# Two-layer transformer trunk with four attention groups and gated feed-forward

A Trainium2 kernel in Tile, and a series of changes to it. Each change is traced through the code, then its result is given.

The kernel keeps the residual in eight SBUF tiles `X` and streams all weights from one flat DRAM tensor, unit by unit, in the order that `upos` counts, through three `raw` slots. ScalarE and VectorE split each unit into a float32r high part `wh` and a low part `wl`, and TensorE sums the products in PSUM: two-bank tiles in `accp` and one-bank tiles in `attp`. Each layer runs four attention groups, an output projection and a feed-forward in eleven groups of 512 hidden columns; gate groups after the first use `ProjSW`, which forms a 2x2 block product from seven products in PSUM. Semaphores and slots are derived from the tile accesses, so what the code must get right is unit order, start flags and slot counts.

## The inputs

The reference program's inputs, by name, type and shape:

~~~text
x: float32 [1, 256, 2048]
attn_norm: float32 [2, 2048]
w_in: float32 [2, 2048, 5700]
mla_q_norm: float32 [2, 512]
w_uq: float32 [2, 512, 768]
mla_kv_norm: float32 [2, 512]
w_ukv: float32 [2, 512, 1024]
fox_forget_bias: float32 [2, 4]
group_norm: float32 [2, 2048]
w_out: float32 [2, 2048, 2048]
ffn_norm: float32 [2, 2048]
w_gate: float32 [2, 2048, 5632]
w_up: float32 [2, 2048, 5632]
w_down: float32 [2, 5632, 2048]
final_norm: float32 [2048]
~~~

## The kernel

This version passes the check below.

~~~python
from contextlib import ExitStack
import numpy as np
import concourse.bass as bass
import concourse.tile as tile
from concourse import mybir
from concourse._compat import with_exitstack
F32 = mybir.dt.float32
F32R = mybir.dt.float32r
AF = mybir.ActivationFunctionType
OP = mybir.AluOpType
AX = mybir.AxisListType
D = 2048
S = 256
DEPTH = 2
KT = D // 128
GW = 512
HID = 5632
FT_ = HID // 128
EPS = 1e-6
NEG = -1e30
LNEXP = "natural_log_exp_and_others"
SC_A = 192 ** -0.5
SC = 128 ** -0.5
LINE = 8
RAW_B, W_B, H_B, Q_B4, T2, SG = 3, 6, 7, 8, 3, 3
NG = HID // 512
GAP_X, GAP_W, GAP_H, GAP_Q = 1, 3, 1, 1
Q_LAT, KV_LAT, K_ROPE = 0, 512, 1024
Q_B, K_B, V_B = 1088, 1600, 2112
Q_C, K_C, V_C, F_C = 2624, 3136, 3648, 4160
Q_D, K_D, V_D = 4164, 4676, 5188
SM_ATT, SM_FFN, SM_GRP, SM_QN, SM_KVN, SM_FB = 0, 16, 32, 48, 52, 56
SM_L = 57
SM_FIN = SM_L * DEPTH
SM_N = SM_FIN + 16
C_ONE, C_SEL, C_TRI, C_ID = 0, 128, 134, 262
C_COS, C_SIN, C_PCOS, C_PSIN = 390, 646, 902, 1158
C_MASK, C_MB, C_MD = 1414, 1798, 2182
C_N = 2566
C_EARLY = C_TRI
def make_consts():
    c = np.zeros((128, C_N), np.float32)
    q = np.arange(128)[:, None]
    k = np.arange(256)[None, :]
    def qk(f):
        return np.concatenate([f(q, k[:, :128]), f(q + 128, k)], 1)
    c[:, C_MASK:C_MASK + 384] = qk(lambda i, j: np.where(j <= i, 0.0, NEG))
    def mult(i, j):
        n = np.zeros(np.broadcast(i, j).shape)
        for window, dil in ((128, 1), (512, 4), (2048, 16)):
            n += (i >= j) & ((i - j) % dil == 0) & (i - j <= window)
        return np.where(n > 0, np.log(np.maximum(n, 1.0)), NEG)
    c[:, C_MB:C_MB + 384] = qk(mult)
    kk = np.arange(128)[:, None]
    qq = np.arange(256)[None, :]
    c[:, C_MD:C_MD + 256] = np.where(kk < qq, 0.0, NEG)
    c[:, C_MD + 256:C_MD + 384] = np.where(kk + 128 < qq[:, 128:], 0.0, NEG)
    pos = np.arange(256, dtype=np.float32)
    p = np.arange(128)
    for dim, oc, os_ in ((128, C_COS, C_SIN), (64, C_PCOS, C_PSIN)):
        half = dim // 2
        inv = np.power(np.float32(10000.0),
                       -np.arange(0, dim, 2, dtype=np.float32) / np.float32(dim)).astype(np.float32)
        ang = (pos[None, :] * inv[p % half][:, None]).astype(np.float32)
        c[:, oc:oc + 256] = np.cos(ang)
        c[:, os_:os_ + 256] = np.sin(ang) * np.where(p % dim < half, 1.0, -1.0)[:, None]
    c[:, C_TRI:C_TRI + 128] = (np.arange(128)[:, None] >= np.arange(128)[None, :])
    c[:, C_ONE:C_ONE + 128] = 1.0
    c[:, C_ID:C_ID + 128] = np.eye(128)
    for h in range(4):
        c[64 + h, C_SEL + h] = 1.0
    c[0, C_SEL + 4] = 1.0
    return c
def unit(m, k0, kk, c0, cols):
    b = np.zeros((kk * 128, cols), np.float32)
    part = m[k0 * 128:(k0 + kk) * 128, c0:c0 + cols]
    b[:, :part.shape[1]] = part
    return b.reshape(kk, 128, cols).transpose(1, 0, 2).reshape(128, kk * cols)
def pair_units(m, c0):
    return [unit(m, 0, 8, c0, 256), unit(m, 8, 8, c0, 256)]
def quad_units(m, c0):
    return [unit(m, 4 * i, 4, c0, 512) for i in range(4)]
def quarters(m, k0, c0):
    w = m[k0 * 128:(k0 + 4) * 128, c0:c0 + 512].reshape(2, 2, 128, 2, 256)
    q = np.stack([w[:, 0, :, 0], w[:, 1, :, 1], w[:, 1, :, 0], w[:, 0, :, 1]], 1)
    return q.transpose(2, 0, 1, 3).reshape(128, 2048)
def down_after(g):
    if g < 2:
        return []
    if g == NG - 1:
        return [(g // 2 - 1, range(8))]
    return [(g // 2 - 1, range(4) if g % 2 == 0 else range(4, 8))]
def pack_weights(w_in, w_uq, w_ukv, w_out, w_gate, w_up, w_down):
    us = []
    for l in range(DEPTH):
        m = w_in[l]
        us += quad_units(m, Q_LAT) + quad_units(m, KV_LAT)
        misc = np.zeros((D, 128), np.float32)
        misc[:, :64] = m[:, K_ROPE:K_ROPE + 64]
        misc[:, 64:68] = m[:, F_C:F_C + 4]
        us.append(unit(misc, 0, 16, 0, 128))
        def qkv(q0, k0, v0):
            r = []
            for c0 in (q0, q0 + 256, k0, k0 + 256):
                r += pair_units(m, c0)
            return r + quad_units(m, v0)
        us += qkv(Q_B, K_B, V_B)
        uq = w_uq[l].reshape(512, 4, 192)
        us.append(unit(uq[:, :, 128:].reshape(512, 256), 0, 4, 0, 256))
        us.append(unit(uq[:, :, :128].reshape(512, 512), 0, 4, 0, 512))
        ukv = w_ukv[l].reshape(512, 4, 256)
        us.append(unit(ukv[:, :, :128].reshape(512, 512), 0, 4, 0, 512))
        us.append(unit(ukv[:, :, 128:].reshape(512, 512), 0, 4, 0, 512))
        us += qkv(Q_C, K_C, V_C)
        us += qkv(Q_D, K_D, V_D)
        m = w_out[l]
        for c0 in range(0, D, 256):
            us.append(unit(m, 0, 6, c0, 256))
            us.append(unit(m, 6, 6, c0, 256))
        for c0 in range(0, D, 512):
            us.append(unit(m, 12, 4, c0, 512))
        def gate(g, i):
            return quarters(w_gate[l], 4 * i, 512 * g)
        def up(g, i):
            return unit(w_up[l], 4 * i, 4, 512 * g, 512)
        def dn(k0, n, ps):
            cols = 2048 // n
            return [unit(w_down[l], k0, n, c0 * cols, cols) for c0 in ps]
        for g in range(NG):
            for i in range(4):
                us += [up(g, i), unit(w_gate[l], 4 * i, 4, 0, 512) if g == 0 else gate(g, i)]
            for c, ps in down_after(g):
                us += dn(8 * c, 8, ps)
        us += dn(8 * (NG // 2), 4, range(4))
    return np.concatenate([u.reshape(-1) for u in us])
def pack_small(attn_norm, mla_q_norm, mla_kv_norm, fox_forget_bias, group_norm, ffn_norm, final_norm):
    s = np.zeros((128, SM_N), np.float32)
    for l in range(DEPTH):
        b = l * SM_L
        s[:, b + SM_ATT:b + SM_ATT + 16] = attn_norm[l].reshape(16, 128).T
        s[:, b + SM_FFN:b + SM_FFN + 16] = ffn_norm[l].reshape(16, 128).T
        s[:, b + SM_GRP:b + SM_GRP + 16] = group_norm[l].reshape(16, 128).T
        s[:, b + SM_QN:b + SM_QN + 4] = mla_q_norm[l].reshape(4, 128).T
        s[:, b + SM_KVN:b + SM_KVN + 4] = mla_kv_norm[l].reshape(4, 128).T
        s[64:68, b + SM_FB] = fox_forget_bias[l]
    s[:, SM_FIN:SM_FIN + 16] = final_norm.reshape(16, 128).T
    return s
@with_exitstack
def trunk(ctx: ExitStack, tc: tile.TileContext, x_d, w_d, sm_d, c_d, out_d):
    nc = tc.nc
    V, A, P = nc.vector, nc.scalar, nc.tensor
    cp = ctx.enter_context(tc.tile_pool(name="cp", bufs=1))
    rawp = ctx.enter_context(tc.tile_pool(name="rawp", bufs=RAW_B))
    gp0 = ctx.enter_context(tc.tile_pool(name="gp0", bufs=1))
    wp = ctx.enter_context(tc.tile_pool(name="wp", bufs=W_B))
    gp = ctx.enter_context(tc.tile_pool(name="gp", bufs=1))
    hp = ctx.enter_context(tc.tile_pool(name="hp", bufs=H_B))
    gp1 = ctx.enter_context(tc.tile_pool(name="gp1", bufs=1))
    qp = ctx.enter_context(tc.tile_pool(name="qp", bufs=Q_B4))
    tp = ctx.enter_context(tc.tile_pool(name="tp", bufs=2))
    accp = ctx.enter_context(tc.tile_pool(name="accp", bufs=2, space=bass.MemoryType.PSUM))
    attp = ctx.enter_context(tc.tile_pool(name="attp", bufs=4, space=bass.MemoryType.PSUM))
    A.preload_act_table_set(LNEXP)
    X = [cp.tile([128, 2, S], F32, name=f"X{i}") for i in range(8)]
    for p, n in ((cp, GAP_X), (gp0, GAP_W), (gp, GAP_H), (gp1, GAP_Q)):
        p.tile([128, n * LINE], F32, name="gap")
    XS = [cp.tile([128, 2, 2, S], F32R, name=f"XS{i}") for i in range(8)]
    sm = cp.tile([128, SM_N], F32, name="sm")
    cst = cp.tile([128, C_N], F32, name="cst")
    ones = cst[:, C_ONE:C_ONE + 128]
    ident = cst[:, C_ID:C_ID + 128]
    tri = cst[:, C_TRI:C_TRI + 128]
    exact = cp.tile([128, 260], F32R, name="exact")
    ones_r = exact[:, :128]
    tri_r = exact[:, 132:]
    upos = [0]
    dma = [None]
    def fetch(n=2048, pieces=1, before=None):
        raw = rawp.tile([128, 2048], F32, name="raw")
        src = w_d[upos[0]:upos[0] + 128 * n].rearrange("(p n) -> p n", p=128)
        upos[0] += 128 * n
        w = n // pieces
        for o in range(0, n, w):
            if before is not None:
                before(o // w)
            dma[0] = nc.sync.dma_start(raw[:, o:o + w], src[:, o:o + w])
        return raw
    def load(n=2048, pieces=1, step=1024, before=None):
        raw = fetch(n, pieces, before)
        hs = []
        for o in range(0, n, 1024):
            m = min(1024, n - o)
            wh = wp.tile([128, 1024], F32R, name="wh")
            wl = wp.tile([128, 1024], F32R, name="wl")
            for i in range(0, m, min(step, m)):
                e = i + min(step, m)
                A.activation(wh[:, i:e], raw[:, o + i:o + e], AF.Copy)
                V.tensor_sub(wl[:, i:e], raw[:, o + i:o + e], wh[:, i:e].bitcast(F32))
            hs.append((wh, wl))
        def blk(off, width):
            wh, wl = hs[off // 1024]
            o = off % 1024
            return wh[:, o:o + width], wl[:, o:o + width]
        return blk
    class Acc:
        def __init__(self, t=None):
            self.t = accp.tile([128, 2, 2, S], F32, name="acc") if t is None else t
            self.started = set()
        def mm(self, bank, out, lhsT, rhs, stop):
            P.matmul(out, lhsT, rhs, start=bank not in self.started, stop=stop,
                     skip_group_check=True)
            self.started.add(bank)
        def narrow(self, t, wblk, x, last):
            wh, wl = wblk
            b, out = t // 2, self.t[:, t // 2, t % 2, :]
            self.mm(b, out, wh, x[:, 0, :], False)
            self.mm(b, out, wh, x[:, 1, :], False)
            self.mm(b, out, wl, x[:, 0, :], last)
        def wide(self, t, wblk, x, last):
            wh, wl = wblk
            self.mm(t, self.t[:, t].rearrange("p a b -> p (a b)"), wh,
                    x.rearrange("p a b -> p (a b)"), False)
            self.mm(t, self.t[:, t, 0, :], wl, x[:, 0, :], last)
        def pair(self):
            tmp = tp.tile([128, 2, S], F32, name="lo", tag="t2", bufs=T2)
            A.activation(tmp, self.t[:, :, 1, :], AF.Copy)
            out = tp.tile([128, 2, S], F32, name="hilo", tag="t2", bufs=T2)
            V.tensor_add(out, self.t[:, :, 0, :], tmp)
            return out
        def add_to(self, x):
            V.tensor_add(x, x, self.t[:, :, 0, :])
            V.tensor_add(x, x, self.t[:, :, 1, :])
    def xk(k):
        return XS[k // 2][:, k % 2]
    def proj_pair(src, nk, per):
        acc = Acc()
        k = 0
        while k < nk:
            n = min(per, nk - k)
            blk = load(n * 256)
            for kk in range(n):
                for t in range(2):
                    acc.wide(t, blk(kk * 256 + t * 128, 128), src(k), k == nk - 1)
                k += 1
        return acc
    def proj_quad(src, nk, unit=None, acc=None):
        acc = acc or Acc()
        for k0 in range(0, nk, 4):
            blk = (unit or load)()
            for kk in range(4):
                for t in range(4):
                    acc.narrow(t, blk(kk * 512 + t * 128, 128), src(k0 + kk), k0 + kk == nk - 1)
        return acc.t
    class ProjV:
        def __init__(self, src, nk):
            self.acc, self.src, self.nk = Acc(), src, nk
            self.out = [self.acc.t[:, t].rearrange("p a b -> p (a b)") for t in range(2)]
        def step(self, k0):
            blk = load()
            for kk in range(4):
                x = self.src(k0 + kk)
                wh, wl = blk(kk * 512, 512)
                last = k0 + kk == self.nk - 1
                for t in range(2):
                    ts = slice(t * 128, t * 128 + 128)
                    self.acc.mm(t, self.out[t], x[:, 0, ts], wh, False)
                    self.acc.mm(t, self.out[t], x[:, 0, ts], wl, False)
                    self.acc.mm(t, self.out[t], x[:, 1, ts], wh, last)
    def proj_v(src, nk):
        p = ProjV(src, nk)
        for k0 in range(0, nk, 4):
            p.step(k0)
        return p.out
    class ProjSW:
        def __init__(self, sums):
            self.sums, self.p = sums, None
        def banks(self):
            ps = [attp.tile([128, 2, S], F32, name="att") for _ in range(4)]
            self.p = {1: ps[0][:, 0], 2: ps[0][:, 1], 3: ps[1][:, 0], 6: ps[2][:, 0],
                      7: ps[2][:, 1], 5: ps[3][:, 0], 4: ps[3][:, 1]}
        def step(self, k0):
            if self.p is None:
                self.banks()
            raw = fetch()
            for j in range(2):
                i = k0 // 2 + j
                q = raw[:, 1024 * j:1024 * j + 1024]
                t = tp.tile([128, 1024], F32, name="w_sum", tag="big", bufs=2)
                hs, ls, ht, lt = (wp.tile([128, 1024], F32R, name=n)
                                  for n in ("wh", "wl", "wh", "wl"))
                V.tensor_add(t[:, :512].rearrange("p (a b) -> p a b", a=2),
                             q[:, :512].rearrange("p (a b) -> p a b", a=2),
                             q[:, 768:][:, None, :].to_broadcast([128, 2, 256]))
                V.tensor_add(t[:, 512:768], t[:, :256], q[:, 256:512])
                A.activation(hs[:, :768], q[:, :768], AF.Copy)
                V.tensor_add(t[:, 768:], t[:, 512:768], q[:, 512:768])
                V.tensor_sub(ls[:, :768], q[:, :768], hs[:, :768].bitcast(F32))
                A.activation(ht, t, AF.Copy)
                V.tensor_sub(lt, t, ht.bitcast(F32))
                a, b = slice(0, 128), slice(128, 256)
                x, y = XS[i], self.sums[i]
                for n, xh, xl, wh, wl, o in (
                        (1, x[:, 0, 0, a], x[:, 0, 1, a], hs, ls, 0),
                        (2, x[:, 1, 0, a], x[:, 1, 1, a], hs, ls, 512),
                        (3, y[:, 3, 0, :], y[:, 3, 1, :], hs, ls, 256),
                        (6, y[:, 1, 0, :], y[:, 1, 1, :], ht, lt, 512),
                        (7, y[:, 2, 0, :], y[:, 2, 1, :], ht, lt, 256),
                        (5, y[:, 0, 0, :], y[:, 0, 1, :], ht, lt, 0),
                        (4, x[:, 1, 0, b], x[:, 1, 1, b], ht, lt, 768)):
                    p, c = self.p[n], slice(o, o + 256)
                    first = i == 0 and n in (1, 3, 6, 5)
                    P.matmul(p, xh, wh[:, c], start=first, stop=False, skip_group_check=True)
                    P.matmul(p, xl, wh[:, c], start=False, stop=False, skip_group_check=True)
                    P.matmul(p, xh, wl[:, c], start=False, stop=i == 7, skip_group_check=True)
        def out(self):
            p = self.p
            c = [tp.tile([128, 512], F32, name="ff_g", tag="t2", bufs=T2) for _ in range(2)]
            c11, c12, c21, c22 = c[0][:, :256], c[0][:, 256:], c[1][:, :256], c[1][:, 256:]
            A.activation(c11, p[1], AF.Copy)
            V.tensor_add(c12, c11, p[6])
            V.tensor_add(c11, c11, p[2])
            V.tensor_add(c21, c12, p[7])
            V.tensor_sub(c12, c12, p[5])
            V.tensor_add(c12, c12, p[3])
            V.tensor_sub(c22, c21, p[5])
            V.tensor_add(c21, c21, p[4])
            return c
    def sumsq(srcs):
        tot = None
        for s in srcs:
            sq = tp.tile([128, 2, S], F32, name="sq", tag="sg", bufs=SG)
            A.activation(sq, s, AF.Square)
            if tot is None:
                tot = sq
            else:
                V.tensor_add(tot, tot, sq)
        V.tensor_add(tot[:, 0, :], tot[:, 0, :], tot[:, 1, :])
        return tot
    def rsq(tot, n, name, more=None):
        ps = attp.tile([128, 512], F32, name="att")
        if more is None:
            hl = tp.tile([128, 2, S], F32R, name="ss_hl", tag="sg", bufs=SG)
            A.activation(hl[:, 0, :], tot[:, 0, :], AF.Copy)
            V.tensor_sub(hl[:, 1, :], tot[:, 0, :], hl[:, 0, :].bitcast(F32))
            parts, one = [hl[:, 0, :], hl[:, 1, :]], ones_r
        else:
            parts, one = [tot[:, 0, :], *more], ones
        for i, p in enumerate(parts):
            P.matmul(ps[:, :S], one, p, start=i == 0, stop=i == len(parts) - 1)
        a, ln = tot[:, 1, :], tot[:, 0, :]
        V.tensor_scalar(a, ps[:, :S], 1.0 / n, EPS, op0=OP.mult, op1=OP.add)
        A.activation(ln, a, AF.Ln)
        r0 = tp.tile([128, S], F32, name="rq_r", bufs=1)
        A.activation(r0, ln, AF.Exp, scale=-0.5)
        V.tensor_mul(ln, r0, r0)
        V.scalar_tensor_tensor(a, ln, -0.5, a, op0=OP.mult, op1=OP.mult)
        r = tp.tile([128, S], F32, name=name, bufs=1)
        V.scalar_tensor_tensor(r, a, 1.5, r0, op0=OP.add, op1=OP.mult)
        return r
    def rcol(r, name):
        ps = attp.tile([128, 512], F32, name="att")
        for t in range(2):
            P.matmul(ps[:, t:t + 1], r[:, t * 128:t * 128 + 128], cst[:, C_SEL + 4:C_SEL + 5],
                     start=t == 0, stop=True, skip_group_check=True)
        c = tp.tile([128, 2], F32, name=name, bufs=1)
        V.tensor_copy(c, ps[:, :2])
        return c
    def split_x(i, g0):
        for t in range(2):
            g = sm[:, g0 + 2 * i + t:g0 + 2 * i + t + 1]
            A.activation(XS[i][:, t, 0, :], X[i][:, t, :], AF.Copy, scale=g)
            V.scalar_tensor_tensor(XS[i][:, t, 1, :], X[i][:, t, :], g,
                                   XS[i][:, t, 0, :].bitcast(F32),
                                   op0=OP.mult, op1=OP.subtract)
    def split(dst, v):
        A.activation(dst[:, :, 0, :], v, AF.Copy)
        V.tensor_sub(dst[:, :, 1, :], v, dst[:, :, 0, :].bitcast(F32))
    def b2(t):
        return t[:, None, :].to_broadcast([128, 2, S])
    def rope_pair(out, ps, ct, st, half):
        u = tp.tile([128, 2, S], F32, name="rope_u", tag="t2", bufs=T2)
        V.tensor_mul(out, ps, b2(ct))
        for a in range(0, 128, 2 * half):
            lo, hi = slice(a, a + half), slice(a + half, a + 2 * half)
            for o, i in ((lo, hi), (hi, lo)):
                V.tensor_mul(u[o], ps[i], st[i][:, None, :].to_broadcast([half, 2, S]))
        V.tensor_add(out, out, u)
    def softmax_heads(qk_mm, vt, scale, mask, o):
        st = []
        ss = tp.tile([128, 4, 384], F32, name="sm_s", tag="big", bufs=2)
        for h in range(4):
            s = ss[:, h]
            m = mask(h, s)
            ps = attp.tile([128, 512], F32, name="att")
            qk_mm(h, ps)
            V.scalar_tensor_tensor(s, ps[:, :384], scale, m, op0=OP.mult, op1=OP.add)
            st.append(s)
        blocks = (slice(0, 128), slice(128, 384))
        for s in st:
            nm = tp.tile([128, 2], F32, name="sm_nm", bufs=4)
            rs = tp.tile([128, 2], F32, name="sm_rs", bufs=4)
            for b, sl in enumerate(blocks):
                V.tensor_reduce(nm[:, b:b + 1], s[:, sl], AX.X, OP.max, negate=True)
            for b, sl in enumerate(blocks):
                A.activation(s[:, sl], s[:, sl], AF.Exp, bias=nm[:, b:b + 1],
                             accum_out=rs[:, b:b + 1])
            ri = tp.tile([128, 2], F32, name="sm_ri", bufs=4)
            V.reciprocal(ri, rs)
            for b, sl in enumerate(blocks):
                V.tensor_scalar(s[:, sl], s[:, sl], ri[:, b:b + 1], None, op0=OP.mult)
        pst = []
        sp = tp.tile([128, 4, 384], F32, name="sm_p", tag="big", bufs=2)
        for h, s in enumerate(st):
            pt = attp.tile([128, 512], F32, name="att")
            for j in range(3):
                P.transpose(pt[:, j * 128:j * 128 + 128], s[:, j * 128:j * 128 + 128], ident)
            p = sp[:, h]
            A.activation(p, pt[:, :384], AF.Copy)
            pst.append(p)
        for h in range(4):
            pv(pst[h], vt, h, o[:, h, :])
    def pv(p, vt, h, o):
        po = attp.tile([128, 512], F32, name="att")
        hs = slice(h * 128, h * 128 + 128)
        P.matmul(po[:, :S], vt[0][:, hs], p[:, :S], start=True, stop=False, skip_group_check=True)
        P.matmul(po[:, 128:S], vt[1][:, hs], p[:, S:384], start=False, stop=True,
                 skip_group_check=True)
        V.tensor_copy(o, po[:, :S])
    def qk_plain(qt, kt):
        def f(h, ps):
            P.matmul(ps[:, :128], qt[:, h, :128], kt[:, h, :128], start=True, stop=True,
                     skip_group_check=True)
            P.matmul(ps[:, 128:384], qt[:, h, 128:], kt[:, h, :], start=False, stop=True,
                     skip_group_check=True)
        return f
    def qk_mla(qt, kt, qpe, kpe):
        def f(h, ps):
            pe = qpe[:, h // 2, :]
            kp = kpe[h % 2]
            P.matmul(ps[:, :128], qt[:, h, :128], kt[:, h, :128], start=True, stop=False,
                     skip_group_check=True)
            P.matmul(ps[:, :128], pe[:, :128], kp[:, :128], start=False, stop=True,
                     skip_group_check=True)
            P.matmul(ps[:, 128:384], qt[:, h, 128:], kt[:, h, :], start=False, stop=False,
                     skip_group_check=True)
            P.matmul(ps[:, 128:384], pe[:, 128:], kp, start=False, stop=True,
                     skip_group_check=True)
        return f
    def stick_heads(qt, kt, vt, o):
        zs, es = [], []
        zt = tp.tile([128, 4, 384], F32, name="sm_s", tag="big", bufs=2)
        et = tp.tile([128, 4, 384], F32, name="sm_p", tag="big", bufs=2)
        for h in range(4):
            ps = attp.tile([128, 512], F32, name="att")
            P.matmul(ps[:, :S], kt[:, h, :128], qt[:, h, :], start=True, stop=True,
                     skip_group_check=True)
            P.matmul(ps[:, S:384], kt[:, h, 128:], qt[:, h, 128:], start=False, stop=True,
                     skip_group_check=True)
            z = zt[:, h]
            V.scalar_tensor_tensor(z, ps[:, :384], SC, cst[:, C_MD:C_MD + 384],
                                   op0=OP.mult, op1=OP.add)
            zs.append(z)
        for h, z in enumerate(zs):
            e = et[:, h]
            A.activation(e, z, AF.Abs)
            A.activation(e, e, AF.Exp, scale=-1.0)
            A.activation(e, e, AF.Ln, bias=1.0)
            V.scalar_tensor_tensor(e, z, 0.0, e, op0=OP.max, op1=OP.add)
            es.append(e)
        for z, e in zip(zs, es):
            rc = attp.tile([128, 512], F32, name="att")
            hl = qp.tile([128, 2, 384], F32R, name="e_hl", tag="q4")
            A.activation(hl[:, 0, :], e, AF.Copy)
            V.tensor_sub(hl[:, 1, :], e, hl[:, 0, :].bitcast(F32))
            P.matmul(rc[:, :384], tri_r, hl[:, 0, :], start=True, stop=False, skip_group_check=True)
            P.matmul(rc[:, :384], tri_r, hl[:, 1, :], start=False, stop=True, skip_group_check=True)
            P.matmul(rc[:, 128:S], ones, e[:, S:384], start=False, stop=True, skip_group_check=True)
            V.tensor_sub(z, z, rc[:, :384])
            A.activation(z, z, AF.Exp)
        for h in range(4):
            pv(zs[h], vt, h, o[:, h, :])
    def group(og, l, g):
        tot = sumsq([og[:, 0:2, :], og[:, 2:4, :]])
        r = rsq(tot, GW, "r_g")
        gs = [hp.tile([128, 2, 2, S], F32R, name="h") for _ in range(2)]
        for t in range(4):
            gain = sm[:, l * SM_L + SM_GRP + 4 * g + t:l * SM_L + SM_GRP + 4 * g + t + 1]
            V.scalar_tensor_tensor(og[:, t, :], og[:, t, :], gain, r, op0=OP.mult, op1=OP.mult)
        for t in range(0, 4, 2):
            split(gs[t // 2], og[:, t:t + 2, :])
        return lambda k: gs[k // 2][:, k % 2]
    for l in range(DEPTH):
        sb = l * SM_L
        acc = Acc()
        if l == 0:
            nc.scalar.dma_start(sm, sm_d)
            def first_unit(c=[0]):
                i0 = 2 * c[0]
                first = c[0] == 0
                def x_in(j):
                    i = i0 + (j - 1 if first else j)
                    if i0 <= i < i0 + 2:
                        nc.sync.dma_start(X[i], x_d[:, 2 * i:2 * i + 2, :])
                blk = load(pieces=4 if first else 2, step=512, before=x_in)
                for j in range(2):
                    split_x(i0 + j, SM_ATT)
                c[0] += 1
                return blk
            proj_quad(xk, KT, first_unit, acc)
            with tc.issue_after(dma[0].ins):
                nc.sync.dma_start(cst[:, :C_EARLY], c_d[:, :C_EARLY])
            V.tensor_copy(exact[:, :132], cst[:, :132])
        else:
            proj_quad(xk, KT, None, acc)
        rx = rsq(sumsq(X), D, "r_x")
        rxc = rcol(rx, "rxc")
        def latent(n0, pairs):
            lat = qp.tile([128, 4, S], F32, name="q4")
            ls = [hp.tile([128, 2, 2, S], F32R, name="h") for _ in range(2)]
            for p in range(2):
                V.tensor_mul(lat[:, 2 * p:2 * p + 2, :], pairs[:, p], b2(rx))
            for t in range(4):
                g = sm[:, sb + n0 + t:sb + n0 + t + 1]
                hi = ls[t // 2][:, t % 2, 0, :]
                A.activation(hi, lat[:, t, :], AF.Copy, scale=g)
                V.scalar_tensor_tensor(ls[t // 2][:, t % 2, 1, :], lat[:, t, :], g,
                                       hi.bitcast(F32), op0=OP.mult, op1=OP.subtract)
            tot = sumsq([lat[:, 0:2, :], lat[:, 2:4, :]])
            return (lambda k: ls[k // 2][:, k % 2]), tot
        qlat, tot = latent(SM_QN, acc.t)
        rq = rsq(tot, GW, "r_q")
        kvps = proj_quad(xk, KT)
        if l == 0:
            with tc.issue_after(dma[0].ins):
                nc.sync.dma_start(cst[:, C_EARLY:], c_d[:, C_EARLY:])
            V.tensor_copy(tri_r, tri)
        kvlat, tot = latent(SM_KVN, kvps)
        rkv = rsq(tot, GW, "r_kv")
        rkvc = rcol(rkv, "rkvc")
        rope = {}
        ropes = qp.tile([128, 4, S], F32, name="ropes", tag="q4")
        for nm, c0, r in (("c", C_COS, rx), ("s", C_SIN, rx), ("pc", C_PCOS, rx), ("ps", C_PSIN, rx)):
            rope[nm] = ropes[:, len(rope)]
            V.tensor_mul(rope[nm], cst[:, c0:c0 + S], r)
        acc = Acc()
        blk = load()
        for k in range(KT):
            acc.narrow(0, blk(k * 128, 128), xk(k), k == KT - 1)
        ps = acc.t[:, 0, 0, :]
        rot = qp.tile([128, 4, S], F32, name="rot", tag="q4")
        kpe = [rot[:, 0], rot[:, 1]]
        for t in kpe:
            V.memset(t, 0.0)
        u = tp.tile([128, S], F32, name="kpe_u", tag="t2", bufs=T2)
        V.tensor_mul(kpe[0][:64], ps[:64], rope["pc"][:64])
        V.tensor_mul(u[0:32], ps[32:64], rope["ps"][32:64])
        V.tensor_mul(u[32:64], ps[0:32], rope["ps"][0:32])
        V.tensor_add(kpe[0][:64], kpe[0][:64], u[:64])
        V.tensor_copy(kpe[1][64:128], kpe[0][0:64])
        fr = slice(64, 68)
        cum = tp.tile([128, S], F32, name="cum", bufs=1)
        V.memset(cum, 0.0)
        lf = tp.tile([128, S], F32, name="lf", tag="t2", bufs=T2)
        le = tp.tile([128, S], F32, name="le", tag="t2", bufs=T2)
        V.tensor_mul(lf[fr], ps[fr], rx[fr])
        V.tensor_scalar(lf[fr], lf[fr], sm[fr, sb + SM_FB:sb + SM_FB + 1], None, op0=OP.add)
        A.activation(le[fr], lf[fr], AF.Abs)
        A.activation(le[fr], le[fr], AF.Exp, scale=-1.0)
        A.activation(le[fr], le[fr], AF.Ln, bias=1.0)
        V.scalar_tensor_tensor(lf[fr], lf[fr], 0.0, le[fr], op0=OP.min, op1=OP.subtract)
        V.tensor_tensor_scan(cum[fr], ones[fr, 0:1].to_broadcast([4, S]), lf[fr], 0.0,
                             op0=OP.mult, op1=OP.add)
        def heads_T(kind):
            out = qp.tile([128, 4, S], F32, name="q4")
            for p in range(2):
                t = proj_pair(xk, KT, 8).pair()
                o = out[:, 2 * p:2 * p + 2, :]
                if kind == "rope":
                    rope_pair(o, t, rope["c"], rope["s"], 64)
                else:
                    V.tensor_mul(o, t, b2(rx))
            return out
        def heads_T512(src, r):
            out = qp.tile([128, 4, S], F32, name="q4")
            ps = proj_quad(src, 4)
            for p in range(2):
                V.tensor_mul(out[:, 2 * p:2 * p + 2, :], ps[:, p], b2(r))
            return out
        def heads_v(src, nk, col):
            out = qp.tile([128, 2, 512], F32, name="q4")
            for t, ps in enumerate(proj_v(src, nk)):
                A.activation(out[:, t, :], ps, AF.Copy, scale=col[:, t:t + 1])
            return [out[:, 0, :], out[:, 1, :]]
        grp = {}
        qb = heads_T("rope")
        kb = heads_T("rope")
        vb = heads_v(xk, KT, rxc)
        og = qp.tile([128, 4, S], F32, name="og", tag="q4")
        softmax_heads(qk_plain(qb, kb), vb, SC, lambda h, s: cst[:, C_MB:C_MB + 384], og)
        grp[1] = group(og, l, 1)
        rope["qc"] = rope["pc"]
        V.tensor_mul(rope["qc"], cst[:, C_PCOS:C_PCOS + S], rq)
        rope["qs"] = rope["ps"]
        V.tensor_mul(rope["qs"], cst[:, C_PSIN:C_PSIN + S], rq)
        qpe = rot[:, 2:4]
        acc = Acc()
        blk = load(1024)
        for k in range(4):
            for t in range(2):
                acc.narrow(t, blk(k * 256 + t * 128, 128), qlat(k), k == 3)
        rope_pair(qpe, acc.t[:, 0], rope["qc"], rope["qs"], 32)
        qa = heads_T512(qlat, rq)
        ka = heads_T512(kvlat, rkv)
        va = heads_v(kvlat, 4, rkvc)
        og = qp.tile([128, 4, S], F32, name="og", tag="q4")
        softmax_heads(qk_mla(qa, ka, qpe, kpe), va, SC_A,
                      lambda h, s: cst[:, C_MASK:C_MASK + 384], og)
        grp[0] = group(og, l, 0)
        qc = heads_T("plain")
        kc = heads_T("plain")
        vc = heads_v(xk, KT, rxc)
        cum_hl = tp.tile([128, 2, S], F32R, name="cum_hl", tag="sg", bufs=SG)
        A.activation(cum_hl[:, 0, :], cum, AF.Copy)
        V.tensor_sub(cum_hl[:, 1, :], cum, cum_hl[:, 0, :].bitcast(F32))
        cq = tp.tile([128, 8], F32, name="cq", bufs=1)
        ps = attp.tile([128, 512], F32, name="att")
        for t in range(2):
            P.matmul(ps[:, 4 * t:4 * t + 4], cum[:, t * 128:t * 128 + 128],
                     cst[:, C_SEL:C_SEL + 4], start=t == 0, stop=True, skip_group_check=True)
        V.tensor_copy(cq, ps[:, :8])
        og = qp.tile([128, 4, S], F32, name="og", tag="q4")
        def mask_c(h, mk):
            ps = attp.tile([128, 512], F32, name="att")
            sel = exact[:, 128 + h:129 + h].to_broadcast([128, 128])
            for i in range(2):
                P.matmul(ps[:, :S], sel, cum_hl[:, i, :], start=i == 0, stop=i == 1)
            V.scalar_tensor_tensor(mk[:, :128], cst[:, C_MASK:C_MASK + 128], cq[:, h:h + 1],
                                   ps[:, :128], op0=OP.add, op1=OP.subtract)
            V.scalar_tensor_tensor(mk[:, 128:], cst[:, C_MASK + 128:C_MASK + 384],
                                   cq[:, 4 + h:5 + h], ps[:, :S], op0=OP.add, op1=OP.subtract)
            return mk
        softmax_heads(qk_plain(qc, kc), vc, SC, mask_c, og)
        grp[2] = group(og, l, 2)
        qd = heads_T("plain")
        kd = heads_T("plain")
        vd = heads_v(xk, KT, rxc)
        og = qp.tile([128, 4, S], F32, name="og", tag="q4")
        stick_heads(qd, kd, vd, og)
        grp[3] = group(og, l, 3)
        for p in range(8):
            proj_pair(lambda k: grp[k // 4](k % 4), 12, 6).add_to(X[p])
        def last_out(src, g0):
            for q in range(4):
                blk = load()
                for p in range(2):
                    i = 2 * q + p
                    acc = Acc(attp.tile([128, 1, 2, S], F32, name="att"))
                    for k in range(4):
                        for t in range(2):
                            acc.narrow(t, blk(k * 512 + p * 256 + t * 128, 128), src(k), k == 3)
                    V.tensor_add(X[i], X[i], acc.t[:, 0])
                    if g0 is not None:
                        split_x(i, g0)
        last_out(grp[3], sb + SM_FFN)
        rf = rsq(sumsq(X), D, "r_x")
        sums = []
        for i in range(8):
            xg = tp.tile([128, 2, S], F32, name="xg", tag="sg", bufs=SG)
            for t in range(2):
                g = sm[:, sb + SM_FFN + 2 * i + t:sb + SM_FFN + 2 * i + t + 1]
                A.activation(xg[:, t, :], X[i][:, t, :], AF.Copy, scale=g)
            a11, a12, a21, a22 = xg[:, 0, :128], xg[:, 1, :128], xg[:, 0, 128:], xg[:, 1, 128:]
            y = tp.tile([128, 4, 128], F32, name="x_sum", tag="sg", bufs=SG)
            V.tensor_sub(y[:, 0], a21, a22)
            V.tensor_sub(y[:, 1], y[:, 0], a11)
            V.tensor_sub(y[:, 2], a11, a21)
            V.scalar_tensor_tensor(y[:, 3], a12, -1.0, y[:, 1], op0=OP.mult, op1=OP.subtract)
            yt = qp.tile([128, 4, 2, 128], F32R, name="xs_sum", tag="q4")
            A.activation(yt[:, :, 0, :], y, AF.Copy)
            V.tensor_sub(yt[:, :, 1, :], y, yt[:, :, 0, :].bitcast(F32))
            sums.append(yt)
        last_act = [None]
        rc = []
        def gate_up(g, turn_last):
            up = ProjV(xk, KT)
            gate = ProjV(xk, KT) if g == 0 else ProjSW(sums)
            for i in range(4):
                up.step(4 * i)
                if i == 0 and turn_last is not None:
                    turn_last()
                gate.step(4 * i)
            if g == 0:
                rc.append(rcol(rf, "rxc"))
                rc.append(tp.tile([128, 2], F32, name="rfn", bufs=1))
                V.tensor_scalar(rc[1], rc[0], -1.0, None, op0=OP.mult)
                hid = [tp.tile([128, 512], F32, name="ff_g", tag="t2", bufs=T2) for _ in range(2)]
            else:
                hid = gate.out()
            for t in range(2):
                if g == 0:
                    A.activation(hid[t], gate.out[t], AF.Silu, scale=rc[0][:, t:t + 1])
                else:
                    for h in range(2):
                        o = hid[t][:, h * 256:h * 256 + 256]
                        last_act[0] = A.activation(o, o, AF.Silu, scale=rc[h][:, t:t + 1])
                V.scalar_tensor_tensor(hid[t], up.out[t], rc[0][:, t:t + 1], hid[t],
                                       op0=OP.mult, op1=OP.mult)
            return hid
        def turn(hid):
            hs = [hp.tile([128, 2, 2, S], F32R, name="h") for _ in range(2)]
            for p in range(2):
                pt = attp.tile([128, 2, S], F32, name="att")
                for f in range(2):
                    for t in range(2):
                        P.transpose(pt[:, f, t * 128:t * 128 + 128],
                                    hid[t][:, (2 * p + f) * 128:(2 * p + f + 1) * 128], ident)
                split(hs[p], pt)
            hts.extend(hs)
        hts = []
        def down(c, p):
            proj_pair(lambda k: hts[4 * c + k // 2][:, k % 2], 8, 8).add_to(X[p])
        held = None
        for g in range(NG):
            hid = gate_up(g, held)
            held = lambda v=hid: turn(v)
            if g == NG - 1:
                with tc.issue_after(last_act[0].ins):
                    A.preload_act_table_set(LNEXP)
            todo = [(c, p) for c, ps in down_after(g) for p in ps]
            for n, (c, p) in enumerate(todo):
                down(c, p)
                if n == (0 if g % 2 == 0 else len(todo) - 1):
                    held()
                    held = None
        nxt = (l + 1) * SM_L + SM_ATT if l + 1 < DEPTH else None
        last_out(lambda k: hts[4 * (NG // 2) + k // 2][:, k % 2], nxt)
    parts = sumsq(X[:7])
    sq = tp.tile([128, 2, S], F32, name="sq", tag="sg", bufs=SG)
    A.activation(sq, X[7], AF.Square)
    for i in range(8):
        for t in range(2):
            c = SM_FIN + 2 * i + t
            A.activation(X[i][:, t, :], X[i][:, t, :], AF.Copy, scale=sm[:, c:c + 1])
    r = rsq(parts, D, "r_x", (sq[:, 0, :], sq[:, 1, :]))
    for i in range(8):
        V.tensor_mul(X[i], X[i], b2(r))
        nc.sync.dma_start(out_d[:, 2 * i:2 * i + 2, :], X[i])
    return upos[0]
def build(n_w):
    import concourse.bacc as _bacc
    nc = _bacc.Bacc("TRN2", target_bir_lowering=False, num_devices=1,
                     dynamic_dma_scratch_size=1024)
    x_d = nc.dram_tensor("in_x_dram", (128, KT, S), F32, kind="ExternalInput").ap()
    w_d = nc.dram_tensor("in_w_dram", (n_w,), F32, kind="ExternalInput").ap()
    sm_d = nc.dram_tensor("in_small_dram", (128, SM_N), F32, kind="ExternalInput").ap()
    c_d = nc.dram_tensor("in_const_dram", (128, C_N), F32, kind="ExternalInput").ap()
    out_d = nc.dram_tensor("out_0_dram", (128, KT, S), F32, kind="ExternalOutput").ap()
    with tile.TileContext(nc, schedule_with_timeline_sim=True) as tc:
        trunk(tc, x_d, w_d, sm_d, c_d, out_d)
    return nc
def kernel(x, attn_norm, w_in, mla_q_norm, w_uq, mla_kv_norm, w_ukv, fox_forget_bias,
           group_norm, w_out, ffn_norm, w_gate, w_up, w_down, final_norm):
    from concourse.bass_utils import run_bass_kernel_spmd as _run
    x = np.asarray(x)
    w = pack_weights(*(np.asarray(a) for a in (w_in, w_uq, w_ukv, w_out, w_gate, w_up, w_down)))
    small = pack_small(*(np.asarray(a) for a in (attn_norm, mla_q_norm, mla_kv_norm,
                                                 fox_forget_bias, group_norm, ffn_norm, final_norm)))
    nc = build(w.shape[0])
    arrays = {
        "in_x_dram": np.ascontiguousarray(x.reshape(S, KT, 128).transpose(2, 1, 0)),
        "in_w_dram": w,
        "in_small_dram": small,
        "in_const_dram": make_consts(),
    }
    r = _run(nc, [arrays], core_ids=[0])
    o = r.results[0]["out_0_dram"]
    return np.ascontiguousarray(o.transpose(2, 1, 0)).reshape(1, S, D)
~~~

## The check

Each version is built for the chip and then run in the instruction-level simulator with its race detector on. The run must end, and the outputs must be finite and agree with the reference within bounds. A version can fail by a data race (a PSUM bank conflict among them), a semaphore race, a deadlock, NaN or inf, wrong values, a read of memory that it has not written, or a refusal by the build. The simulator fills memory that was never written with NaN and refuses most reads of bytes that still belong to an earlier tile. Tile gives a tile its slot at its first write; tiles of one tag take their slots in the order in which the code first writes them, while other ready work may be reordered; a deadlock over slots is found when the kernel is built.

## Change 1, to the kernel above

~~~diff
--- before.py
+++ after.py
@@ -24,7 +24,6 @@
 LINE = 8
 RAW_B, W_B, H_B, Q_B4, T2, SG = 3, 6, 7, 8, 3, 3
 NG = HID // 512
-GAP_X, GAP_W, GAP_H, GAP_Q = 1, 3, 1, 1
 Q_LAT, KV_LAT, K_ROPE = 0, 512, 1024
 Q_B, K_B, V_B = 1088, 1600, 2112
 Q_C, K_C, V_C, F_C = 2624, 3136, 3648, 4160
@@ -162,8 +161,8 @@
     attp = ctx.enter_context(tc.tile_pool(name="attp", bufs=4, space=bass.MemoryType.PSUM))
     A.preload_act_table_set(LNEXP)
     X = [cp.tile([128, 2, S], F32, name=f"X{i}") for i in range(8)]
-    for p, n in ((cp, GAP_X), (gp0, GAP_W), (gp, GAP_H), (gp1, GAP_Q)):
-        p.tile([128, n * LINE], F32, name="gap")
+    for p in (cp, gp0, gp, gp1):
+        p.tile([128, LINE], F32, name="gap")
     XS = [cp.tile([128, 2, 2, S], F32R, name=f"XS{i}") for i in range(8)]
     sm = cp.tile([128, SM_N], F32, name="sm")
     cst = cp.tile([128, C_N], F32, name="cst")
@@ -273,14 +272,11 @@
         return p.out
     class ProjSW:
         def __init__(self, sums):
-            self.sums, self.p = sums, None
-        def banks(self):
+            self.sums = sums
             ps = [attp.tile([128, 2, S], F32, name="att") for _ in range(4)]
             self.p = {1: ps[0][:, 0], 2: ps[0][:, 1], 3: ps[1][:, 0], 6: ps[2][:, 0],
                       7: ps[2][:, 1], 5: ps[3][:, 0], 4: ps[3][:, 1]}
         def step(self, k0):
-            if self.p is None:
-                self.banks()
             raw = fetch()
             for j in range(2):
                 i = k0 // 2 + j
@@ -321,9 +317,9 @@
             V.tensor_add(c11, c11, p[2])
             V.tensor_add(c21, c12, p[7])
             V.tensor_sub(c12, c12, p[5])
-            V.tensor_add(c12, c12, p[3])
             V.tensor_sub(c22, c21, p[5])
             V.tensor_add(c21, c21, p[4])
+            V.tensor_add(c12, c12, p[3])
             return c
     def sumsq(srcs):
         tot = None
@@ -350,7 +346,7 @@
         a, ln = tot[:, 1, :], tot[:, 0, :]
         V.tensor_scalar(a, ps[:, :S], 1.0 / n, EPS, op0=OP.mult, op1=OP.add)
         A.activation(ln, a, AF.Ln)
-        r0 = tp.tile([128, S], F32, name="rq_r", bufs=1)
+        r0 = tp.tile([128, S], F32, name="rq_r", tag="t2", bufs=T2)
         A.activation(r0, ln, AF.Exp, scale=-0.5)
         V.tensor_mul(ln, r0, r0)
         V.scalar_tensor_tensor(a, ln, -0.5, a, op0=OP.mult, op1=OP.mult)
@@ -663,6 +659,9 @@
                         split_x(i, g0)
         last_out(grp[3], sb + SM_FFN)
         rf = rsq(sumsq(X), D, "r_x")
+        rfc = rcol(rf, "rxc")
+        rfn = tp.tile([128, 2], F32, name="rfn", bufs=1)
+        V.tensor_scalar(rfn, rfc, -1.0, None, op0=OP.mult)
         sums = []
         for i in range(8):
             xg = tp.tile([128, 2, S], F32, name="xg", tag="sg", bufs=SG)
@@ -680,57 +679,50 @@
             V.tensor_sub(yt[:, :, 1, :], y, yt[:, :, 0, :].bitcast(F32))
             sums.append(yt)
         last_act = [None]
-        rc = []
         def gate_up(g, turn_last):
             up = ProjV(xk, KT)
-            gate = ProjV(xk, KT) if g == 0 else ProjSW(sums)
+            if g == 0:
+                for i in range(4):
+                    up.step(4 * i)
+            gate = ProjSW(sums)
             for i in range(4):
-                up.step(4 * i)
+                gate.step(4 * i)
+                if g > 0:
+                    up.step(4 * i)
                 if i == 0 and turn_last is not None:
                     turn_last()
-                gate.step(4 * i)
-            if g == 0:
-                rc.append(rcol(rf, "rxc"))
-                rc.append(tp.tile([128, 2], F32, name="rfn", bufs=1))
-                V.tensor_scalar(rc[1], rc[0], -1.0, None, op0=OP.mult)
-                hid = [tp.tile([128, 512], F32, name="ff_g", tag="t2", bufs=T2) for _ in range(2)]
-            else:
-                hid = gate.out()
+            hid = gate.out()
             for t in range(2):
-                if g == 0:
-                    A.activation(hid[t], gate.out[t], AF.Silu, scale=rc[0][:, t:t + 1])
-                else:
-                    for h in range(2):
-                        o = hid[t][:, h * 256:h * 256 + 256]
-                        last_act[0] = A.activation(o, o, AF.Silu, scale=rc[h][:, t:t + 1])
-                V.scalar_tensor_tensor(hid[t], up.out[t], rc[0][:, t:t + 1], hid[t],
+                for col, r in ((slice(0, 256), rfc), (slice(256, 512), rfn)):
+                    last_act[0] = A.activation(hid[t][:, col], hid[t][:, col], AF.Silu,
+                                               scale=r[:, t:t + 1])
+                V.scalar_tensor_tensor(hid[t], up.out[t], rfc[:, t:t + 1], hid[t],
                                        op0=OP.mult, op1=OP.mult)
             return hid
         def turn(hid):
+            pt = accp.tile([128, 2, 2, S], F32, name="acc")
             hs = [hp.tile([128, 2, 2, S], F32R, name="h") for _ in range(2)]
+            for f in range(4):
+                for t in range(2):
+                    P.transpose(pt[:, f // 2, f % 2, t * 128:t * 128 + 128],
+                                hid[t][:, f * 128:f * 128 + 128], ident)
             for p in range(2):
-                pt = attp.tile([128, 2, S], F32, name="att")
-                for f in range(2):
-                    for t in range(2):
-                        P.transpose(pt[:, f, t * 128:t * 128 + 128],
-                                    hid[t][:, (2 * p + f) * 128:(2 * p + f + 1) * 128], ident)
-                split(hs[p], pt)
+                split(hs[p], pt[:, p])
             hts.extend(hs)
         hts = []
         def down(c, p):
             proj_pair(lambda k: hts[4 * c + k // 2][:, k % 2], 8, 8).add_to(X[p])
         held = None
         for g in range(NG):
-            hid = gate_up(g, held)
-            held = lambda v=hid: turn(v)
+            hid = gate_up(g, None if held is None else (lambda v=held: turn(v)))
+            held = hid
             if g == NG - 1:
                 with tc.issue_after(last_act[0].ins):
                     A.preload_act_table_set(LNEXP)
-            todo = [(c, p) for c, ps in down_after(g) for p in ps]
-            for n, (c, p) in enumerate(todo):
+            for n, (c, p) in enumerate((c, p) for c, ps in down_after(g) for p in ps):
                 down(c, p)
-                if n == (0 if g % 2 == 0 else len(todo) - 1):
-                    held()
+                if n == 0 and g % 2 == 0:
+                    turn(hid)
                     held = None
         nxt = (l + 1) * SM_L + SM_ATT if l + 1 < DEPTH else None
         last_out(lambda k: hts[4 * (NG // 2) + k // 2][:, k % 2], nxt)
~~~

The change computes every gate group with ProjSW, reorders the up and gate steps, moves turn's transposes into an accp tile, and rearranges some temporaries. Two things are to be checked: whether accp's two slots suffice for turn's pt beside the live up accumulator, and whether the units of pack_weights have the order and layout that the new gate_up fetches, group 0 included.

`accp` has two slots of `[128, 2, 2, S]` F32, two banks each, beside four one-bank `att` slots. In a group with a held `hid`, `gate.step(0)` and `up.step(0)` run before `turn_last()`, so the up accumulator takes one slot and `pt` the other. The two `split` calls are the only readers of `pt` and free it before any `down` opens an accumulator. In an even group `turn(hid)` follows a `down`, when the last `scalar_tensor_tensor` has already read `up.out`. Two slots suffice.

`pack_weights` is not in the diff. It emits `up(g, i)` and then the gate unit, for each `i`. The new `gate_up` fetches gate first and up second when `g > 0`, so each `ProjSW` step splits up weights as if they were quarters, and each up step multiplies by quartered gate weights.

Group 0 fetches four up units and then four gate units: `up.step(4)` receives gate unit 0 and `gate.step(0)` receives `up(0, 2)`. Its gate units are plain `unit(w_gate[l], 4 * i, 4, 0, 512)`, while `ProjSW` needs quarters. Unit sizes agree, so the values are finite and wrong.

Verdict: it gives wrong values.

Result: the version gave wrong values.

~~~text
output 0 (1, 256, 2048): relative error 6.095e-01 (under 2e-2 is asked for); farthest at (0, 68, 406): 2.4311277866363525 for -0.5166657567024231
~~~

## Change 2, to the kernel above

~~~diff
--- before.py
+++ after.py
@@ -24,7 +24,8 @@
 LINE = 8
 RAW_B, W_B, H_B, Q_B4, T2, SG = 3, 6, 7, 8, 3, 3
 NG = HID // 512
-GAP_X, GAP_W, GAP_H, GAP_Q = 1, 3, 1, 1
+GAP_X, GAP_W, GAP_H, GAP_Q = 1, 5, 1, 7
+STEPS = ("u0", "g0", "u1", "g1", "u2", "g2", "g3", "u3")
 Q_LAT, KV_LAT, K_ROPE = 0, 512, 1024
 Q_B, K_B, V_B = 1088, 1600, 2112
 Q_C, K_C, V_C, F_C = 2624, 3136, 3648, 4160
@@ -127,8 +128,12 @@
             cols = 2048 // n
             return [unit(w_down[l], k0, n, c0 * cols, cols) for c0 in ps]
         for g in range(NG):
-            for i in range(4):
-                us += [up(g, i), unit(w_gate[l], 4 * i, 4, 0, 512) if g == 0 else gate(g, i)]
+            for what in STEPS:
+                i = int(what[1])
+                if what[0] == "u":
+                    us.append(up(g, i))
+                else:
+                    us.append(unit(w_gate[l], 4 * i, 4, 0, 512) if g == 0 else gate(g, i))
             for c, ps in down_after(g):
                 us += dn(8 * c, 8, ps)
         us += dn(8 * (NG // 2), 4, range(4))
@@ -252,12 +257,15 @@
                     acc.narrow(t, blk(kk * 512 + t * 128, 128), src(k0 + kk), k0 + kk == nk - 1)
         return acc.t
     class ProjV:
-        def __init__(self, src, nk):
-            self.acc, self.src, self.nk = Acc(), src, nk
-            self.out = [self.acc.t[:, t].rearrange("p a b -> p (a b)") for t in range(2)]
+        def __init__(self, src, nk, out=None):
+            self.acc, self.src, self.nk = Acc(out), src, nk
+            self.out = out or [self.acc.t[:, t].rearrange("p a b -> p (a b)") for t in range(2)]
         def step(self, k0):
             blk = load()
-            for kk in range(4):
+            self.half(k0, blk, 0)
+            self.half(k0, blk, 2)
+        def half(self, k0, blk, k1):
+            for kk in range(k1, k1 + 2):
                 x = self.src(k0 + kk)
                 wh, wl = blk(kk * 512, 512)
                 last = k0 + kk == self.nk - 1
@@ -276,8 +284,9 @@
             self.sums, self.p = sums, None
         def banks(self):
             ps = [attp.tile([128, 2, S], F32, name="att") for _ in range(4)]
-            self.p = {1: ps[0][:, 0], 2: ps[0][:, 1], 3: ps[1][:, 0], 6: ps[2][:, 0],
-                      7: ps[2][:, 1], 5: ps[3][:, 0], 4: ps[3][:, 1]}
+            self.p = {2: ps[0][:, 0], 6: ps[0][:, 1], 1: ps[1][:, 0], 7: ps[2][:, 0],
+                      4: ps[2][:, 1], 5: ps[3][:, 0], 3: ps[3][:, 1]}
+            self.p26, self.first = ps[0], {}
         def step(self, k0):
             if self.p is None:
                 self.banks()
@@ -305,25 +314,34 @@
                         (3, y[:, 3, 0, :], y[:, 3, 1, :], hs, ls, 256),
                         (6, y[:, 1, 0, :], y[:, 1, 1, :], ht, lt, 512),
                         (7, y[:, 2, 0, :], y[:, 2, 1, :], ht, lt, 256),
-                        (5, y[:, 0, 0, :], y[:, 0, 1, :], ht, lt, 0),
-                        (4, x[:, 1, 0, b], x[:, 1, 1, b], ht, lt, 768)):
+                        (4, x[:, 1, 0, b], x[:, 1, 1, b], ht, lt, 768),
+                        (5, y[:, 0, 0, :], y[:, 0, 1, :], ht, lt, 0)):
                     p, c = self.p[n], slice(o, o + 256)
-                    first = i == 0 and n in (1, 3, 6, 5)
-                    P.matmul(p, xh, wh[:, c], start=first, stop=False, skip_group_check=True)
+                    first = i == 0 and n in (1, 2, 3, 7)
+                    m = P.matmul(p, xh, wh[:, c], start=first, stop=False, skip_group_check=True)
+                    if i == 0:
+                        self.first[n] = m.ins
+                        lead = {6: 2, 4: 7, 5: 3}.get(n)
+                        if lead:
+                            tc.add_manual_dep(
+                                self.first[lead], m.ins.name,
+                                mybir.DependencyInfo(mybir.DependencyClass.NoSync,
+                                                     mybir.DependencyReason.DATA),
+                                reason="the first product of a bank opens it")
                     P.matmul(p, xl, wh[:, c], start=False, stop=False, skip_group_check=True)
                     P.matmul(p, xh, wl[:, c], start=False, stop=i == 7, skip_group_check=True)
         def out(self):
             p = self.p
             c = [tp.tile([128, 512], F32, name="ff_g", tag="t2", bufs=T2) for _ in range(2)]
-            c11, c12, c21, c22 = c[0][:, :256], c[0][:, 256:], c[1][:, :256], c[1][:, 256:]
-            A.activation(c11, p[1], AF.Copy)
-            V.tensor_add(c12, c11, p[6])
-            V.tensor_add(c11, c11, p[2])
-            V.tensor_add(c21, c12, p[7])
+            c12, c21, c22 = c[0][:, 256:], c[1][:, :256], c[1][:, 256:]
+            one = tp.tile([128, S], F32, name="p1", tag="sg", bufs=SG)
+            A.activation(one, p[1], AF.Copy)
+            V.tensor_add(c[0].rearrange("p (a b) -> p a b", a=2), b2(one), self.p26)
+            V.tensor_add(c22, c12, p[7])
             V.tensor_sub(c12, c12, p[5])
             V.tensor_add(c12, c12, p[3])
-            V.tensor_sub(c22, c21, p[5])
-            V.tensor_add(c21, c21, p[4])
+            V.tensor_add(c21, c22, p[4])
+            V.tensor_sub(c22, c22, p[5])
             return c
     def sumsq(srcs):
         tot = None
@@ -683,12 +701,23 @@
         rc = []
         def gate_up(g, turn_last):
             up = ProjV(xk, KT)
-            gate = ProjV(xk, KT) if g == 0 else ProjSW(sums)
-            for i in range(4):
-                up.step(4 * i)
-                if i == 0 and turn_last is not None:
-                    turn_last()
-                gate.step(4 * i)
+            if g == 0:
+                gate = ProjV(xk, KT, [attp.tile([128, 512], F32, name="att") for _ in range(2)])
+            else:
+                gate = ProjSW(sums)
+            for n, what in enumerate(STEPS):
+                k0 = 4 * int(what[1])
+                if what[0] == "u":
+                    blk = load()
+                    up.half(k0, blk, 0)
+                    if n == 0 and turn_last is not None:
+                        turn_last()
+                    if n == len(STEPS) - 1:
+                        up.half(k0, blk, 2)
+                else:
+                    gate.step(k0)
+                    if STEPS[n - 1][0] == "u":
+                        up.half(k0, blk, 2)
             if g == 0:
                 rc.append(rcol(rf, "rxc"))
                 rc.append(tp.tile([128, 2], F32, name="rfn", bufs=1))
~~~

The change interleaves up halves with gate steps by STEPS, regroups ProjSW's products over its banks with manual dependencies, and rewrites out. Two things are to be checked: whether each tc.add_manual_dep edge makes products 6, 4 and 5 follow the products in self.first that open their banks, and whether wp's slots can hold an up unit's second half across gate.step.

`tc.add_manual_dep(` gets `self.first[lead]` as the end the edge runs from and `m.ins.name` as the end it runs to. An edge runs from the instruction that waits to the one it waits for: `tc.issue_after(ins)` draws its edges to `ins` from the instructions that it makes wait for `ins`. So at `i == 0` product 2 waits for 6, 7 for 4 and 3 for 5. Each pair shares a bank, `ps[0]`, `ps[2]` or `ps[3]`, and accesses to one bank of a tile keep code order, so 6 also waits for 2, 4 for 7 and 5 for 3. Three circles close.

An up unit takes two `wh` slots and a gate step four, which is `W_B` = 6. Up halves need no gate product, so they drain.

The gate pairs do not. `hs` and `ht` of `i` = 0 stay held, and those of 1 and 2 queue behind them: six slots. The copy into `hs` of `i` = 3 waits. Its `raw` and the next two units' fill three `raw` slots; `w_sum` of 3 and 4 fill both `big` slots. Nothing can move.

Verdict: it deadlocks.

Result: the version deadlocked.

~~~text
DeadlockException: Deadlock detected!
Tile raw_4684 (needed by I-4685, InstDMACopy from kernel.py::191) is waiting for a slot of tag 'raw' (without tag= or offset=, a tile's tag is its name) of pool 'rawp' (bufs=3); all of that tag's slots are held by raw_4502, raw_4582, raw_4604.
Tile wh_4538 (needed by I-4544, InstActivation from kernel.py::304) is waiting for a slot of tag 'wh' (without tag= or offset=, a tile's tag is its name) of pool 'wp' (bufs=6); all of that tag's slots are held by wh_4403, wh_4405, wh_4436, wh_4438, wh_4505, wh_4507.
Tile w_sum_4639 (needed by I-4644, InstTensorTensor from kernel.py::300) is waiting for a slot of tag 'big' of pool 'tp' (bufs=2); all of that tag's slots are held by w_sum_4537, w_sum_4606.
[cut]
~~~

## Change 3, to the kernel above

~~~diff
--- before.py
+++ after.py
@@ -1,4 +1,4 @@
-from contextlib import ExitStack
+from contextlib import ExitStack, nullcontext
 import numpy as np
 import concourse.bass as bass
 import concourse.tile as tile
@@ -24,7 +24,8 @@
 LINE = 8
 RAW_B, W_B, H_B, Q_B4, T2, SG = 3, 6, 7, 8, 3, 3
 NG = HID // 512
-GAP_X, GAP_W, GAP_H, GAP_Q = 1, 3, 1, 1
+GAP_X, GAP_W, GAP_H, GAP_Q = 1, 5, 1, 7
+STEPS = ("u0", "g0", "u1", "g1", "u2", "g2", "g3", "u3")
 Q_LAT, KV_LAT, K_ROPE = 0, 512, 1024
 Q_B, K_B, V_B = 1088, 1600, 2112
 Q_C, K_C, V_C, F_C = 2624, 3136, 3648, 4160
@@ -127,8 +128,12 @@
             cols = 2048 // n
             return [unit(w_down[l], k0, n, c0 * cols, cols) for c0 in ps]
         for g in range(NG):
-            for i in range(4):
-                us += [up(g, i), unit(w_gate[l], 4 * i, 4, 0, 512) if g == 0 else gate(g, i)]
+            for what in STEPS:
+                i = int(what[1])
+                if what[0] == "u":
+                    us.append(up(g, i))
+                else:
+                    us.append(unit(w_gate[l], 4 * i, 4, 0, 512) if g == 0 else gate(g, i))
             for c, ps in down_after(g):
                 us += dn(8 * c, 8, ps)
         us += dn(8 * (NG // 2), 4, range(4))
@@ -252,12 +257,15 @@
                     acc.narrow(t, blk(kk * 512 + t * 128, 128), src(k0 + kk), k0 + kk == nk - 1)
         return acc.t
     class ProjV:
-        def __init__(self, src, nk):
-            self.acc, self.src, self.nk = Acc(), src, nk
-            self.out = [self.acc.t[:, t].rearrange("p a b -> p (a b)") for t in range(2)]
+        def __init__(self, src, nk, out=None):
+            self.acc, self.src, self.nk = Acc(out), src, nk
+            self.out = out or [self.acc.t[:, t].rearrange("p a b -> p (a b)") for t in range(2)]
         def step(self, k0):
             blk = load()
-            for kk in range(4):
+            self.half(k0, blk, 0)
+            self.half(k0, blk, 2)
+        def half(self, k0, blk, k1):
+            for kk in range(k1, k1 + 2):
                 x = self.src(k0 + kk)
                 wh, wl = blk(kk * 512, 512)
                 last = k0 + kk == self.nk - 1
@@ -276,8 +284,9 @@
             self.sums, self.p = sums, None
         def banks(self):
             ps = [attp.tile([128, 2, S], F32, name="att") for _ in range(4)]
-            self.p = {1: ps[0][:, 0], 2: ps[0][:, 1], 3: ps[1][:, 0], 6: ps[2][:, 0],
-                      7: ps[2][:, 1], 5: ps[3][:, 0], 4: ps[3][:, 1]}
+            self.p = {2: ps[0][:, 0], 6: ps[0][:, 1], 1: ps[1][:, 0], 7: ps[2][:, 0],
+                      4: ps[2][:, 1], 5: ps[3][:, 0], 3: ps[3][:, 1]}
+            self.p26, self.first = ps[0], {}
         def step(self, k0):
             if self.p is None:
                 self.banks()
@@ -298,32 +307,35 @@
                 A.activation(ht, t, AF.Copy)
                 V.tensor_sub(lt, t, ht.bitcast(F32))
                 a, b = slice(0, 128), slice(128, 256)
-                x, y = XS[i], self.sums[i]
+                x, y, opened = XS[i], self.sums[i], {}
                 for n, xh, xl, wh, wl, o in (
                         (1, x[:, 0, 0, a], x[:, 0, 1, a], hs, ls, 0),
                         (2, x[:, 1, 0, a], x[:, 1, 1, a], hs, ls, 512),
                         (3, y[:, 3, 0, :], y[:, 3, 1, :], hs, ls, 256),
                         (6, y[:, 1, 0, :], y[:, 1, 1, :], ht, lt, 512),
                         (7, y[:, 2, 0, :], y[:, 2, 1, :], ht, lt, 256),
-                        (5, y[:, 0, 0, :], y[:, 0, 1, :], ht, lt, 0),
-                        (4, x[:, 1, 0, b], x[:, 1, 1, b], ht, lt, 768)):
+                        (4, x[:, 1, 0, b], x[:, 1, 1, b], ht, lt, 768),
+                        (5, y[:, 0, 0, :], y[:, 0, 1, :], ht, lt, 0)):
                     p, c = self.p[n], slice(o, o + 256)
-                    first = i == 0 and n in (1, 3, 6, 5)
-                    P.matmul(p, xh, wh[:, c], start=first, stop=False, skip_group_check=True)
+                    first = i == 0 and n in (1, 2, 3, 7)
+                    lead = {6: 2, 4: 7, 5: 3}.get(n) if i == 0 else None
+                    with tc.issue_after(opened[lead]) if lead else nullcontext():
+                        opened[n] = P.matmul(p, xh, wh[:, c], start=first, stop=False,
+                                             skip_group_check=True).ins
                     P.matmul(p, xl, wh[:, c], start=False, stop=False, skip_group_check=True)
                     P.matmul(p, xh, wl[:, c], start=False, stop=i == 7, skip_group_check=True)
         def out(self):
             p = self.p
             c = [tp.tile([128, 512], F32, name="ff_g", tag="t2", bufs=T2) for _ in range(2)]
-            c11, c12, c21, c22 = c[0][:, :256], c[0][:, 256:], c[1][:, :256], c[1][:, 256:]
-            A.activation(c11, p[1], AF.Copy)
-            V.tensor_add(c12, c11, p[6])
-            V.tensor_add(c11, c11, p[2])
-            V.tensor_add(c21, c12, p[7])
+            c12, c21, c22 = c[0][:, 256:], c[1][:, :256], c[1][:, 256:]
+            one = tp.tile([128, S], F32, name="p1", tag="sg", bufs=SG)
+            A.activation(one, p[1], AF.Copy)
+            V.tensor_add(c[0].rearrange("p (a b) -> p a b", a=2), b2(one), self.p26)
+            V.tensor_add(c22, c12, p[7])
             V.tensor_sub(c12, c12, p[5])
             V.tensor_add(c12, c12, p[3])
-            V.tensor_sub(c22, c21, p[5])
-            V.tensor_add(c21, c21, p[4])
+            V.tensor_add(c21, c22, p[4])
+            V.tensor_sub(c22, c22, p[5])
             return c
     def sumsq(srcs):
         tot = None
@@ -683,12 +695,23 @@
         rc = []
         def gate_up(g, turn_last):
             up = ProjV(xk, KT)
-            gate = ProjV(xk, KT) if g == 0 else ProjSW(sums)
-            for i in range(4):
-                up.step(4 * i)
-                if i == 0 and turn_last is not None:
-                    turn_last()
-                gate.step(4 * i)
+            if g == 0:
+                gate = ProjV(xk, KT, [attp.tile([128, 512], F32, name="att") for _ in range(2)])
+            else:
+                gate = ProjSW(sums)
+            for n, what in enumerate(STEPS):
+                k0 = 4 * int(what[1])
+                if what[0] == "u":
+                    blk = load()
+                    up.half(k0, blk, 0)
+                    if n == 0 and turn_last is not None:
+                        turn_last()
+                    if n == len(STEPS) - 1:
+                        up.half(k0, blk, 2)
+                else:
+                    gate.step(k0)
+                    if STEPS[n - 1][0] == "u":
+                        up.half(k0, blk, 2)
             if g == 0:
                 rc.append(rcol(rf, "rxc"))
                 rc.append(tp.tile([128, 2], F32, name="rfn", bufs=1))
~~~

The change interleaves up halves with gate steps by STEPS, regroups ProjSW's products over its banks under tc.issue_after, and rewrites out. Two things are to be checked: whether products 6, 4 and 5 are each issued after the start=True product that opens their bank, and whether wp's slots can hold an up unit's second half across gate.step.

`self.p` puts products 2 and 6 in `ps[0]`, 1 in `ps[1]`, 7 and 4 in `ps[2]`, 5 and 3 in `ps[3]`, each tile one 2 KiB bank. The loop order is 1, 2, 3, 6, 7, 4, 5, and `first` covers 1, 2, 3 and 7, so each bank has one start. At `i == 0`, `tc.issue_after(opened[lead])` queues 6 behind 2, 4 behind 7 and 5 behind 3. The Trainium skill's page "TensorE: Matmul & The Clock Gate" says matmuls start and complete in program order. The start clears the whole bank's written bits, so the second product's first matmul overwrites its own columns and later ones add.

An up unit takes two `wh` and two `wl` slots, one of each held until its second half; a gate step takes four of each, which makes `W_B` = 6. That half reads tiles already written and no gate product waits for it, so slots come free. `pack_weights` follows the same `STEPS`, and all four up units get both halves.

In `out`, `c22` holds the shared sum until `c21` and the last subtraction have used it, and each VectorE instruction reads one PSUM tensor.

Verdict: it passes the check.

Result: the version passed the check.
